# A change to a kernel

A Trainium2 kernel in Tile. Each change is traced through the code before it is run; then its result is given, and at the end why.

## The inputs

From the reference program:

~~~python
D_MODEL = 1024
BATCH = 1
SEQ = 1024
DEPTH = 2
N_MIXERS = 2
PLE_DIM = 256
CONV_DIM = D_MODEL
CONV_WIDTH = 31
HEAD_DIM = 64
HEADS_PER_GROUP = 8
DILATION_GROUPS = ((128, 1), (512, 4), (2048, 16))
N_GROUPS = len(DILATION_GROUPS)
QKV_DIM = N_GROUPS * HEADS_PER_GROUP * HEAD_DIM
ATTN_OUT_DIM = HEADS_PER_GROUP * HEAD_DIM
BLOCK = 128
ROPE_THETA = 500000.0
ROT_DIM = HEAD_DIM // 4
EPS = 1e-6
NEG_INF = -1e30
N_CONV_LAYERS = (DEPTH + 1) // 2
N_ATTN_LAYERS = DEPTH // 2
OUT_SCALE = (2.0 * DEPTH) ** -0.5
PLE_SCALE = 0.5
DEPTH_2 = 1
GRID_W = 64
NA_HEADS = 8
NA_HEAD_DIM = 64
NA_WIDTH = NA_HEADS * NA_HEAD_DIM
NA_ROWS = 8
NA_COLS = 16
RET_HEADS = 4
RET_QK_DIM = 64
RET_V_DIM = 2 * RET_QK_DIM
RET_QK_WIDTH = RET_HEADS * RET_QK_DIM
RET_V_WIDTH = RET_HEADS * RET_V_DIM
RET_CHUNK = 128
ROPE_BASE = 10000.0
MIX_WIDTH = NA_WIDTH + RET_V_WIDTH
IN_WIDTH = 3 * NA_WIDTH + 2 * RET_QK_WIDTH + 2 * RET_V_WIDTH
D_FF = 4 * D_MODEL
NEG = -1e30
F32 = jnp.float32
def setup_inputs(seed=0):
    out = dict(first_inputs(seed))
    for name, value in second_inputs(seed + 1).items():
        if name != "x":
            out[name + "_2"] = value
    return out
def setup_inputs(seed=0):
    import zlib
    import numpy as np
    out = dict(_drawn_inputs(seed))
    spreads = {}
    factors = {'norm_g': 8.0,
     'conv_dw_b': 6.37,
     'conv_ln_g': 8.0,
     'conv_ln_b': 8.0,
     'attn_q_norm': 8.0,
     'attn_k_norm': 8.0,
     'ple_norm_g': 64.0,
     'na_rpb_2': 200.0,
     'ret_norm_gain_2': 51.17,
     'norm_mix_2': 10.303,
     'norm_mlp_2': 51.744,
     'norm_final_2': 19.182}
    for name, (base, spread) in spreads.items():
        noise = np.random.default_rng([zlib.crc32(name.encode()), seed]).standard_normal(out[name].shape)
        drawn = base * np.exp(spread * noise) if base else spread * noise
        out[name] = __import__('jax').numpy.asarray(drawn.astype(out[name].dtype))
    for name, factor in factors.items():
        out[name] = (out[name] * factor).astype(out[name].dtype)
    return out
~~~

## The kernel

This version passes the check below. Parts that the changes do not touch are left out, as marked.

~~~python
import math
from contextlib import ExitStack
import numpy as np
import concourse.bass as bass
import concourse.tile as tile
from concourse import mybir
from concourse.masks import make_identity
F32 = mybir.dt.float32
FR = mybir.dt.float32r
BF = mybir.dt.bfloat16
I32 = mybir.dt.int32
AF = mybir.ActivationFunctionType
ALU = mybir.AluOpType
AX = mybir.AxisListType
PSUM = bass.MemoryType.PSUM
P = 128
S = 1024
D = 1024
KT = D // P
NT = S // P
EPS = 1e-6
NEG = -1e30
TAPS = 31
PAD = TAPS - 1
POOL_TAPS = 11
V_LG, V_LB, V_DB, N_VEC = range(4)
G_N0, G_P0, G_N1, G_P1, G_MIX, G_MLP, G_FIN = range(7)
class Kern:
    def __init__(self, tc, A):
        self.tc, self.nc, self.A = tc, tc.nc, A
        self.uid = 0
        self.w_size = 1024
        self.dma_rr = 0
    def nm(self, s):
        self.uid += 1
        return f"{s}_{self.uid}"
    def pool(self, ctx, name, side=None, space=None, bufs=1):
        kw = dict(name=name, bufs=bufs, reuse_waits="tile")
        if side is not None:
            kw["side"] = side
        if space is not None:
            kw["space"] = space
        return ctx.enter_context(self.tc.tile_pool(**kw))
    def t(self, pool, shape, dt, tag, bufs=1):
        return pool.tile(shape, dt, tag=tag, name=self.nm(tag), bufs=bufs)
    def split(self, hi, lo, src, hi_eng="act", lo_eng="dve"):
        nc = self.nc
        if hi_eng == "act":
            nc.scalar.activation(hi, src, AF.Copy)
        elif hi_eng == "dve":
            nc.vector.tensor_copy(hi, src)
        else:
            nc.gpsimd.tensor_copy(hi, src)
        eng = nc.vector if lo_eng == "dve" else nc.gpsimd
        eng.tensor_tensor(out=lo, in0=src, in1=hi.bitcast(F32), op=ALU.subtract)
    def mm(self, *shape):
        return self.t(self.psm, list(shape) or [P, 512], F32, "mm", 2)
    def tr(self, *shape):
        return self.t(self.psm, list(shape) or [P, 4, P], F32, "tr", 2)
    def split_ps(self, hi, lo, src, scale=1.0):
        self.nc.scalar.activation(hi, src, AF.Copy, scale=scale)
        if scale == 1.0:
            self.nc.vector.tensor_tensor(out=lo, in0=src, in1=hi.bitcast(F32), op=ALU.subtract)
        else:
            self.nc.vector.scalar_tensor_tensor(out=lo, in0=src, scalar=scale, in1=hi.bitcast(F32),
                                                op0=ALU.mult, op1=ALU.subtract)
    def wpieces(self, pool, src, kt, n, per=None, hi_eng="act", lo_eng="dve"):
        nc = self.nc
        per = per or max(1, self.w_size // n)
        got = []
        for k0 in range(0, kt, per):
            kk = min(per, kt - k0)
            st = self.t(pool, [P, self.w_size], F32, "ws", self.ws_bufs)
            nc.sync.dma_start(st[:, : kk * n], src[:, k0 * n : (k0 + kk) * n])
            hi = self.t(pool, [P, self.w_size], FR, "w", self.w_bufs)
            lo = self.t(pool, [P, self.w_size], FR, "w", self.w_bufs)
            self.split(hi[:, : kk * n], lo[:, : kk * n], st[:, : kk * n], hi_eng, lo_eng)
            for k in range(kk):
                got.append((hi[:, k * n : (k + 1) * n], lo[:, k * n : (k + 1) * n]))
        return got
    def mm3(self, out, stat, mov, first, last):
        nc = self.nc
        (sh, sl), (mh, ml) = stat, mov
        nc.tensor.matmul(out, sh, mh, start=first, stop=False)
        nc.tensor.matmul(out, sh, ml, start=False, stop=False)
        nc.tensor.matmul(out, sl, mh, start=False, stop=last)
    def rstd(self, pool, ssq, n, width, tag="rstd"):
        nc = self.nc
        r = self.t(pool, [P, n], F32, tag, 4)
        nc.gpsimd.tensor_scalar(out=r, in0=ssq, scalar1=1.0 / width, scalar2=EPS, op0=ALU.mult, op1=ALU.add)
        nc.gpsimd.tensor_tensor(out=r, in0=r, in1=self.mhalf[:, :n], op=ALU.pow)
        return r
    def gain(self, pool, n, bufs=2):
        g = self.t(pool, [P, D], F32, "gain", bufs)
        self.nc.scalar.dma_start(g, self.A["gains"][n : n + 1, :].to_broadcast([P, D]))
        return g
    def normed(self, pool, x, gain, bufs=2):
        nc = self.nc
        junk = self.t(pool, [P, D], BF, "junk", 1)
        ssq = self.t(pool, [P, 1], F32, "ssq", 4)
        nc.scalar.activation(junk, x, AF.Square, accum_out=ssq)
        r = self.rstd(pool, ssq, 1, D, "rx")
        h = self.t(pool, [P, D], F32, "h", bufs)
        nc.vector.scalar_tensor_tensor(out=h, in0=x, scalar=r, in1=gain, op0=ALU.mult, op1=ALU.mult)
        return h
    def turn(self, h, hi, lo):
        nc = self.nc
        kt = h.shape[1] // P
        for k0 in range(0, kt, 4):
            kk = min(4, kt - k0)
            pt = self.tr()
            for k in range(kk):
                nc.tensor.transpose(pt[:, k, :], h[:, (k0 + k) * P : (k0 + k + 1) * P], self.ident)
            self.split_ps(hi(k0, kk), lo(k0, kk), pt[:, :kk, :])
    def full_dst(self, T, i):
        def g(k, kk):
            return T[:, k, i * P : (i + 1) * P] if kk == 1 else T[:, k : k + kk, i * P : (i + 1) * P]
        return g
    def tile_dst(self, T):
        def g(k, kk):
            return T[:, k, :] if kk == 1 else T[:, k : k + kk, :]
        return g
    def newH(self):
        return (self.t(self.hpool, [P, KT, S], FR, "Hh"), self.t(self.hpool, [P, KT, S], FR, "Hl"))
    def norm_into(self, pool, x, H, i, gain):
        h = self.normed(pool, x, gain)
        self.turn(h, self.full_dst(H[0], i), self.full_dst(H[1], i))
    def setup(self, ctx):
        nc, A = self.nc, self.A
        c = self.pool(ctx, "const", side="left")
        self.cpool = c
        self.ident = self.t(c, [P, P], F32, "ident")
        make_identity(nc, self.ident)
        self.vec = self.t(c, [P, N_VEC * 8], F32, "vec")
        nc.sync.dma_start(self.vec, A["vec"])
        self.hpool = self.pool(ctx, "H", side="right")
        self.psm = self.pool(ctx, "psm", space=PSUM)
        self.mhalf = self.t(c, [P, 16], F32, "mhalf")
        nc.gpsimd.memset(self.mhalf, -0.5)
def ple_proj(K, l, pp, wp, pl):
    nc, A = K.nc, K.A
# ... lines 142 to 155 left out
def layer0_segment(K, x_in, x1, x2, pp, zt, sg):
    with ExitStack() as ctx:
        K.ws_bufs, K.w_bufs, K.w_size = 2, 16, 1024
        wp = K.pool(ctx, "w0", side="left")
        pl = K.pool(ctx, "l0", side="right")
        ps = K.pool(ctx, "ps0", space=PSUM)
        conv_part(K, x_in, zt, sg, pp, wp, pl, ps)
        return conv_out_part(K, x_in, zt, sg, pp, x1, x2, wp, pl, ps)
def conv_part(K, x_in, zt, sg, pp, wp, pl, ps):
    nc, A = K.nc, K.A
    H = K.newH()
# ... lines 167 to 173 left out
    def chan_gemm(w, n):
        out = K.mm()
        for k in range(KT):
            c = slice(n * 512, (n + 1) * 512)
            K.mm3(out, w[k], (H[0][:, k, c], H[1][:, k, c]), k == 0, k == KT - 1)
        return out
    ys = {}
    def ab(m):
        wb = K.wpieces(wp, A["conv_w_in"][8 + m], KT, P)
        wa = K.wpieces(wp, A["conv_w_in"][m], KT, P)
        y = K.t(pl, [P, PAD + S], F32, "y", 4)
        ys[m] = y
        nc.gpsimd.memset(y[:, :PAD], 0.0)
        for n in range(2):
            pb = chan_gemm(wb, n)
            sb = K.t(pl, [P, 512], F32, "sig", 3)
            nc.scalar.activation(sb, pb, AF.Sigmoid)
            pa = chan_gemm(wa, n)
            nc.vector.tensor_tensor(out=y[:, PAD + n * 512 : PAD + (n + 1) * 512], in0=pa, in1=sb, op=ALU.mult)
# ... lines 193 to 196 left out
        nv = TAPS - POOL_TAPS
# ... lines 198 to 216 left out
    def gate(m):
        w = K.wpieces(wp, A["conv_w_in"][16 + m], KT, P)
        for n in range(2):
            pg = chan_gemm(w, n)
            g = K.t(pl, [P, 512], F32, "sig", 3)
            nc.scalar.activation(g, pg, AF.Silu)
            nc.sync.dma_start(sg[m][:, n * 512 : (n + 1) * 512], g)
    todo = [(ab, m) for m in range(8)] + [(gate, m) for m in range(8)] + [(lambda l: ple_proj(K, l, pp, wp, pl), 0)]
# ... lines 225 to 233 left out
class TokPhase:
    def __init__(self, K, w_src, kt, prep, done, wp, pl, tags=("ah", "al")):
        self.K, self.w_src, self.kt, self.prep_f, self.done = K, w_src, kt, prep, done
        self.wp, self.pl, self.tags = wp, pl, tags
        self.act, self.w = {}, None
    def load(self):
        if self.w is None:
            self.w = [self.K.wpieces(self.wp, self.w_src[n], self.kt, 512) for n in range(2)]
    def prep(self, i):
        K = self.K
        hi, lo = [K.t(self.pl, [P, self.kt, P], FR, t, 2 if self.tags[0] != self.tags[1] else 4) for t in self.tags]
        self.act[i] = (hi, lo, self.prep_f(i, hi, lo))
    def gemm(self, i):
        K = self.K
        self.load()
        hi, lo, more = self.act.pop(i)
        outs = []
        for n in range(2):
            out = K.mm()
            for k in range(self.kt):
                K.mm3(out, (hi[:, k, :], lo[:, k, :]), self.w[n][k], k == 0, k == self.kt - 1)
            outs.append(out)
        self.done(i, outs, more)
def run_tok(phases, ahead=2, fill=None):
    seq = [(p, i) for p in phases for i in range(NT)]
    for n in range(min(ahead, len(seq))):
        seq[n][0].prep(seq[n][1])
    if fill is not None:
        fill()
    for n, (p, i) in enumerate(seq):
        p.load()
        if n + ahead < len(seq):
            q, j = seq[n + ahead]
            q.prep(j)
        p.gemm(i)
def ple_phase(K, l, x1, x2, pp, gcol, wp, pl, **kw):
    nc, A = K.nc, K.A
    gp, gn = K.gain(pl, G_P0 if l == 0 else G_P1), K.gain(pl, gcol)
    def prep(i, hi, lo):
        xi = K.t(pl, [P, D], F32, "x", 3)
        nc.sync.dma_start(xi, x1[i * P : (i + 1) * P, :])
        ppi = K.t(pl, [P, D], F32, "pp", 2)
        nc.sync.dma_start(ppi, pp[l][i * P : (i + 1) * P, :])
        h = K.normed(pl, xi, gp)
        K.turn(h, K.tile_dst(hi), K.tile_dst(lo))
        return xi, ppi
    def done(i, outs, more):
        xi, ppi = more
        for n, out in enumerate(outs):
            c = slice(n * 512, (n + 1) * 512)
            s = K.t(pl, [P, 512], F32, "sig", 3)
            nc.scalar.activation(s, out, AF.Sigmoid)
            nc.gpsimd.tensor_tensor(out=s, in0=s, in1=ppi[:, c], op=ALU.mult)
            nc.vector.tensor_tensor(out=xi[:, c], in0=xi[:, c], in1=s, op=ALU.add)
        nc.sync.dma_start(x2[i * P : (i + 1) * P, :], xi)
        if i == 0:
            ph.H = K.newH()
        K.norm_into(pl, xi, ph.H, i, gn)
    ph = TokPhase(K, A["ple_w_gate"][l], KT, prep, done, wp, pl, **kw)
    return ph
def residual(K, i, outs, x_old, x_new, pl):
    nc = K.nc
    xi = K.t(pl, [P, D], F32, "x", 3)
    nc.sync.dma_start(xi, x_old[i * P : (i + 1) * P, :])
    for n, out in enumerate(outs):
        c = slice(n * 512, (n + 1) * 512)
        nc.vector.tensor_tensor(out=xi[:, c], in0=out, in1=xi[:, c], op=ALU.add)
    if x_new is not None:
        nc.sync.dma_start(x_new[i * P : (i + 1) * P, :], xi)
    return xi
def conv_out_part(K, x_in, zt, sg, pp, x1, x2, wp, pl, ps):
    nc, A = K.nc, K.A
    def prep(i, hi, lo):
        z = K.t(pl, [P, KT, P], F32, "h", 2)
        g = K.t(pl, [P, KT, P], F32, "pp", 2)
        c = slice(i * P, (i + 1) * P)
        nc.sync.dma_start(z, zt.rearrange("m p t -> p m t")[:, :, c])
        nc.sync.dma_start(g, sg.rearrange("m p t -> p m t")[:, :, c])
        pt = K.t(ps, [P, KT, P], F32, "acc", 2)
        for m in range(KT):
            nc.tensor.transpose(pt[:, m, :], z[:, m, :], K.ident)
        st = K.t(pl, [P, 2, 6], F32, "st", 2)
        for n in range(2):
            nc.vector.bn_stats(st[:, n, :], pt[:, 4 * n : 4 * n + 4, :].rearrange("p a b -> p (a b)"))
        mv = K.t(pl, [P, 2], F32, "mv", 2)
        nc.vector.bn_aggr(mv, st.rearrange("p a b -> p (a b)"))
        r = K.rstd(pl, mv[:, 1:2], 1, 1.0, "rln")
        zn = K.t(pl, [P, KT, P], F32, "h", 2)
        nc.vector.tensor_scalar(out=zn, in0=pt, scalar1=mv[:, 0:1], scalar2=r,
                                op0=ALU.subtract, op1=ALU.mult)
        t = K.t(pl, [P, KT, P], F32, "x", 3)
        for k0 in range(0, KT, 4):
            pb = K.tr()
            for k in range(4):
                nc.tensor.transpose(pb[:, k, :], zn[:, k0 + k, :], K.ident)
            for k in range(4):
                m = k0 + k
                nc.scalar.activation(t[:, m, :], pb[:, k, :], AF.Silu,
                                     scale=K.vec[:, V_LG * 8 + m : V_LG * 8 + m + 1],
                                     bias=K.vec[:, V_LB * 8 + m : V_LB * 8 + m + 1])
        nc.vector.tensor_tensor(out=t, in0=t, in1=g, op=ALU.mult)
        K.split(hi, lo, t)
    def done(i, outs, more):
        residual(K, i, outs, x_in, x1, pl)
    def fill():
        ple_proj(K, 1, pp, wp, pl)
    a = TokPhase(K, A["conv_w_out"], KT, prep, done, wp, pl, tags=("y", "y"))
# ... lines 341 to 343 left out
DIL = (1, 4, 16)
ROT = 16
INV_FREQ = [float(v) for v in (np.float32(1.0) / np.power(np.float32(500000.0), np.arange(0, 16, 2, dtype=np.float32) / np.float32(16)))]
TWO_PI = 2.0 * math.pi
RND = 12582912.0
def two_pi_parts():
    a = np.float32(6.28125)
    b = np.float32(np.frombuffer((np.array([TWO_PI - float(a)], np.float32).view(np.uint32) & np.uint32(0xFFFFF000)).tobytes(), np.float32)[0])
    c = np.float32(TWO_PI - float(a) - float(b))
    return float(a), float(b), float(c)
def rope_tables(K, pl):
    nc, A = K.nc, K.A
# ... lines 356 to 383 left out
    TC = K.t(pl, [P, 24, 2, 16], F32, "TC")
    TS = K.t(pl, [P, 24, 2, 16], F32, "TS")
# ... lines 386 to 395 left out
def attn_segment(K, H, y_dram):
    nc, tc, A = K.nc, K.tc, K.A
    gdram = [[tc.dram_tile([S, 264], F32, name=f"go{g}{hh}") for hh in range(2)] for g in (1, 2)]
    gdram = {1: gdram[0], 2: gdram[1]}
    with ExitStack() as ctx:
        K.ws_bufs, K.w_bufs, K.w_size = 3, 20, 768
        wp = K.pool(ctx, "wC", side="left")
        pl = K.pool(ctx, "attn", side="right")
        ps = K.pool(ctx, "ps2", space=PSUM)
# ... lines 405 to 412 left out
        def stat(g, s):
            def f(T, k):
                if g == 2:
                    return T[:, k, s : S : 8]
                if g == 1:
                    return T[:, k, s // 2 + 512 * (s % 2) : 512 * (s % 2 + 1) : 4]
                return T[:, k, s * P : (s + 1) * P]
            return lambda k: (f(H[0], k), f(H[1], k))
        def stage_a(c, g, hh, s, w):
# ... lines 422 to 439 left out
            V = K.t(pl, [P, 4, P], FR, "V", 4)
# ... lines 441 to 460 left out
        def stage_b(c, g, hh, s, cur, prev):
# ... lines 462 to 475 left out
            if g == 0:
                G = K.t(pl, [P, 3, 264], F32, "G0", 2)
# ... lines 478 to 537 left out
        steps = [(g, hh, s) for g in (2, 1, 0) for hh in range(2) for s in range(NT)]
        ws = {}
        def weights(g, hh):
            if (g, hh) not in ws:
                ws.clear()
                ws[(g, hh)] = K.wpieces(wp, A["attn_w_qkv"][g * 2 + hh], KT, 768, per=1)
            return ws[(g, hh)]
        def run_a(n):
            g, hh, s = steps[n]
            r = stage_a(c, g, hh, s, weights(g, hh))
            c["n"] += 1
            return r
        done = {0: run_a(0)}
        for n, (g, hh, s) in enumerate(steps):
# ... lines 552 to 555 left out
            done.pop(n - 1, None)
def attn_out_segment(K, H, y_dram, pp, x2, x3, x4):
    nc, A = K.nc, K.A
    with ExitStack() as ctx:
        K.ws_bufs, K.w_bufs, K.w_size = 3, 17, 1024
        wp = K.pool(ctx, "wD", side="left")
        pl = K.pool(ctx, "tok1", side="right")
        wg = K.wpieces(wp, A["attn_w_gate"], KT, 512)
        def prep(i, hi, lo):
            y = K.t(pl, [P, 512], F32, "h", 2)
            t = slice(i * P, (i + 1) * P)
            nc.sync.dma_start(y, y_dram[t, :])
            out = K.mm()
            for k in range(KT):
                K.mm3(out, (H[0][:, k, t], H[1][:, k, t]), wg[k], k == 0, k == KT - 1)
            g = K.t(pl, [P, 512], F32, "sig", 3)
            nc.scalar.activation(g, out, AF.Silu)
            nc.vector.tensor_tensor(out=y, in0=y, in1=g, op=ALU.mult)
            K.turn(y, K.tile_dst(hi), K.tile_dst(lo))
        def done(i, outs, more):
            residual(K, i, outs, x2, x3, pl)
# ... lines 577 to 580 left out
NA_BAND = (0, 8, 24, 32)
def decay_tables(K, pl):
    nc, A = K.nc, K.A
    z = K.t(pl, [P, 8], F32, "z")
    nc.sync.dma_start(z, A["decay"])
    cv = K.t(pl, [P, 4], F32, "cvec")
    nc.sync.dma_start(cv, A["ret_idx"])
    diff = K.t(pl, [P, 2, P], F32, "diff")
    nc.sync.dma_start(diff, A["ret_diff"])
    e = K.t(pl, [P, 8], F32, "dec_e")
    nc.scalar.activation(e, z, AF.Exp)
    ts = lambda out, a, s1, s2, o0, o1: nc.vector.tensor_scalar(out=out, in0=a, scalar1=s1, scalar2=s2, op0=o0, op1=o1)
    tt = lambda out, a, b, op: nc.vector.tensor_tensor(out=out, in0=a, in1=b, op=op)
    new = lambda n: K.t(pl, [P, 8], F32, n)
    es, s, s2, a, b, m = new("es"), new("ss"), new("s2"), new("sa"), new("sb8"), new("sm")
    nc.vector.tensor_scalar(out=es, in0=e, scalar1=0.5, scalar2=None, op0=ALU.min)
    ts(a, es, -1.0, 2.0, ALU.mult, ALU.add)
    nc.vector.reciprocal(a, a)
    tt(s, es, a, ALU.mult)
    tt(s2, s, s, ALU.mult)
    nc.vector.memset(a, 1.0 / 19.0)
    for n in range(17, 0, -2):
        tt(a, a, s2, ALU.mult)
        nc.vector.tensor_scalar(out=a, in0=a, scalar1=1.0 / n, scalar2=None, op0=ALU.add)
    tt(a, a, s, ALU.mult)
    nc.vector.tensor_scalar(out=a, in0=a, scalar1=-2.0, scalar2=None, op0=ALU.mult)
    ts(b, e, -1.0, 1.0, ALU.mult, ALU.add)
    nc.vector.tensor_scalar(out=b, in0=b, scalar1=1e-30, scalar2=None, op0=ALU.max)
    nc.scalar.activation(b, b, AF.Ln)
    nc.vector.tensor_scalar(out=m, in0=e, scalar1=0.5, scalar2=None, op0=ALU.is_gt)
    lg = new("lg")
    tt(b, b, a, ALU.subtract)
    tt(b, b, m, ALU.mult)
    tt(lg, a, b, ALU.add)
    DT = K.t(pl, [P, 4, P], F32, "DT")
    for h in range(4):
        nc.vector.tensor_scalar(out=DT[:, h, :], in0=diff[:, 1, :], scalar1=lg[:, 4 + h : 5 + h], scalar2=None, op0=ALU.mult)
        nc.vector.scalar_tensor_tensor(out=DT[:, h, :], in0=diff[:, 0, :], scalar=lg[:, h : h + 1], in1=DT[:, h, :],
                                       op0=ALU.mult, op1=ALU.add)
    nc.scalar.activation(DT, DT, AF.Exp)
    nc.vector.tensor_scalar(out=DT, in0=DT, scalar1=0.125, scalar2=None, op0=ALU.mult)
    xi = K.t(pl, [P, 4, 2], F32, "xi")
    ze = K.t(pl, [P, 4, 2], F32, "ze")
    cd = K.t(pl, [P, 4], F32, "cd")
    for d in range(2):
        l = lg[:, 4 * d : 4 * d + 4]
        nc.vector.tensor_scalar(out=xi[:, :, d], in0=l, scalar1=cv[:, d : d + 1], scalar2=None, op0=ALU.mult)
        nc.vector.tensor_scalar(out=ze[:, :, d], in0=l, scalar1=cv[:, 2 + d : 3 + d], scalar2=None, op0=ALU.mult)
        nc.vector.tensor_scalar(out=cd[64 * d : 64 * d + 64, :], in0=lg[64 * d : 64 * d + 64, 4 * d : 4 * d + 4],
                                scalar1=128.0, scalar2=None, op0=ALU.mult)
    nc.scalar.activation(xi, xi, AF.Exp)
    nc.scalar.activation(ze, ze, AF.Exp)
    nc.vector.tensor_scalar(out=ze, in0=ze, scalar1=0.125, scalar2=None, op0=ALU.mult)
    nc.scalar.activation(cd, cd, AF.Exp)
    return DT, xi, ze, cd
def mix_segment(K, H, mix):
    nc, tc, A = K.nc, K.tc, K.A
    nvd = tc.dram_tile([S, 8, P], FR, name="nvd")
    nqd = tc.dram_tile([4, 2, 2, P, S], FR, name="nqd")
    with ExitStack() as ctx:
        K.ws_bufs, K.w_bufs, K.w_size = 2, 9, 1024
        wp = K.pool(ctx, "wE", side="left")
        ev = K.pool(ctx, "ev", side="left")
        ps = K.pool(ctx, "ps4", space=PSUM)
        w = {}
        def tok_gemm(name, i):
            if name not in w:
                w[name] = K.wpieces(wp, A[name], KT, 512)
            out = K.mm()
            t = slice(i * P, (i + 1) * P)
            for k in range(KT):
                K.mm3(out, (H[0][:, k, t], H[1][:, k, t]), w[name][k], k == 0, k == KT - 1)
            return out
        def nv(i):
            out = tok_gemm("w_in2_nv", i).rearrange("p (h d) -> p h d", h=8)
            v = K.t(ev, [P, 8, 2, 64], FR, "ev", 2)
            K.split_ps(v[:, :, 0, :], v[:, :, 1, :], out)
            nc.gpsimd.dma_start(nvd[i * P : (i + 1) * P], v.rearrange("p h x d -> p h (x d)"))
        def nqk(pr, which, n):
            name = f"nqk{pr}{which}"
            if name not in w:
                w[name] = K.wpieces(wp, A["w_in2_nqk"][which * 4 + pr], KT, P)
            c = slice(n * 512, (n + 1) * 512)
            out = K.mm()
            for k in range(KT):
                K.mm3(out, w[name][k], (H[0][:, k, c], H[1][:, k, c]), k == 0, k == KT - 1)
            e = K.t(ev, [P, 2, 512], FR, "ev", 2)
            if which == 0:
                v = lambda x: e[:, x, :].rearrange("p (b r c) -> p b r c", b=4, r=8)
                K.split_ps(v(0), v(1), out.rearrange("p (r b c) -> p b r c", r=8, b=4))
            else:
                K.split_ps(e[:, 0, :], e[:, 1, :], out, 0.125)
            nc.gpsimd.dma_start(nqd[pr, which].rearrange("x p t -> p x t")[:, :, c], e)
        todo = [(nv, (i,)) for i in range(NT)] + [(nqk, (pr, wh, n)) for pr in range(4) for wh in range(2) for n in range(2)]
        def fill(n):
            for _ in range(min(n, len(todo))):
                f, a = todo.pop(0)
                f(*a)
        with ExitStack() as c2:
            retention(K, mix, tok_gemm, fill, K.pool(c2, "ret", side="right"), ps)
        fill(len(todo))
        with ExitStack() as c2:
            neighbourhood(K, mix, nvd, nqd, K.pool(c2, "na", side="right"), ps)
def retention(K, mix, tok_gemm, fill, pl, ps):
    nc, tc, A = K.nc, K.tc, K.A
    DT, xi, ze, cd = decay_tables(K, pl)
    cs = K.t(pl, [P, 2, NT, 32], F32, "cs")
    nc.sync.dma_start(cs, A["ret_trig"])
    vd = tc.dram_tile([NT, P, 4, 2, P], FR, name="rvd")
    qk = [None] * NT
    kv = [None] * NT
    for i in range(NT):
        out = tok_gemm("w_in2_rqk", i)
        raw = K.t(pl, [P, 8, 64], F32, "raw", 2)
        nc.scalar.activation(raw, out.rearrange("p (h d) -> p h d", h=8), AF.Copy)
        r = K.t(pl, [P, 8, 64], F32, "rqk", NT)
        c = cs[:, 0, i, :].unsqueeze(1).to_broadcast([P, 8, 32])
        s = cs[:, 1, i, :].unsqueeze(1).to_broadcast([P, 8, 32])
        tt = K.t(pl, [P, 2, 8, 32], F32, "kz", 2)
        t1, t2 = tt[:, 0], tt[:, 1]
        g = nc.gpsimd
        g.tensor_tensor(out=t1, in0=raw[:, :, 32:64], in1=s, op=ALU.mult)
        g.tensor_tensor(out=r[:, :, 0:32], in0=raw[:, :, 0:32], in1=c, op=ALU.mult)
# ... lines 704 to 707 left out
        qk[i] = r
    for i in range(NT):
        out = tok_gemm("w_in2_rv", i).rearrange("p (h d) -> p h d", h=4)
        v = K.t(pl, [P, 4, 2, P], FR, "rVs", 2)
        K.split_ps(v[:, :, 0, :], v[:, :, 1, :], out)
# ... lines 713 to 737 left out
    def zeros():
        z = K.t(pl, [P, 4, P], F32, "raw", 2)
        nc.gpsimd.memset(z, 0.0)
        return z
    fill(2)
    for i in range(NT):
        v = K.t(pl, [P, 4, 2, P], FR, "rVs", 2)
        nc.gpsimd.dma_start(v, vd[i])
        qx = K.t(pl, [P, 4, 2, 64], F32, "kz", 2)
        nc.gpsimd.tensor_tensor(out=qx, in0=qk[i][:, 0:4, :].unsqueeze(2).to_broadcast([P, 4, 2, 64]),
                                in1=xi.unsqueeze(3).to_broadcast([P, 4, 2, 64]), op=ALU.mult)
        th = K.t(pl, [P, 8, P], FR, "rth", 2)
        tl = K.t(pl, [P, 8, P], FR, "rtl", 2)
        for half, src in ((0, qk[i].rearrange("p h d -> p (h d)")), (1, qx.rearrange("p h d e -> p (h d e)"))):
            pt = K.tr()
            for j in range(4):
                nc.tensor.transpose(pt[:, j, :], src[:, j * P : (j + 1) * P], K.ident)
            K.split_ps(th[:, 4 * half : 4 * half + 4, :], tl[:, 4 * half : 4 * half + 4, :], pt)
        sp = [K.t(ps, [P, 2, P], F32, "s", 2) for _ in range(2)]
        for j in range(2):
            for a in range(2):
                r = slice(64 * a, 64 * a + 64)
                K.mm3(sp[a][:, j, :], (th[r, 2 + j, :], tl[r, 2 + j, :]), (th[r, j, :], tl[r, j, :]), True, True)
        sd = K.t(pl, [P, 4, P], F32, "raw", 2)
        for a in range(2):
            nc.vector.tensor_tensor(out=sd[:, a::2, :], in0=sp[a], in1=DT[:, a::2, :], op=ALU.mult)
        sh = K.t(pl, [P, 4, P], FR, "rsh", 2)
        sl = K.t(pl, [P, 4, P], FR, "rsl", 2)
        K.split(sh, sl, sd)
        stt = K.t(pl, [P, 4, 2, P], FR, "Sst", 2)
        for d, src in enumerate((kv[i - 1] if i > 0 else zeros(), kv[i + 1] if i + 1 < NT else zeros())):
            rows = slice(64 * d, 64 * d + 64)
            K.split(stt[rows, :, 0, :], stt[rows, :, 1, :], src[rows], lo_eng="pool")
        r = K.t(pl, [P, 4, P], F32, "rr", 2)
        for hp in range(2):
            o = K.t(ps, [P, 2, 2, P], F32, "o", 2)
            for a in range(2):
                h = 2 * hp + a
                nc.tensor.matmul(o[:, a], sh[:, h, :], v[:, h, :, :], start=True, stop=False)
                nc.tensor.matmul(o[:, a, 0, :], sl[:, h, :], v[:, h, 0, :], start=False, stop=False)
                nc.tensor.matmul(o[:, a], th[:, 4 + h, :], stt[:, h, :, :], start=False, stop=False)
                nc.tensor.matmul(o[:, a, 0, :], tl[:, 4 + h, :], stt[:, h, 0, :], start=False, stop=True)
            hs = slice(2 * hp, 2 * hp + 2)
            nc.scalar.activation(r[:, hs, :], o[:, :, 1, :], AF.Copy)
            nc.vector.tensor_tensor(out=r[:, hs, :], in0=o[:, :, 0, :], in1=r[:, hs, :], op=ALU.add)
        mv = K.t(pl, [P, 4, 2], F32, "rmv", 2)
        for h in range(4):
            b = K.t(pl, [P, 6], F32, "rbn", 2)
            nc.vector.bn_stats(b, r[:, h, :])
            nc.vector.bn_aggr(mv[:, h, :], b)
        rs = K.rstd(pl, mv[:, :, 1], 4, 1.0, "rrs")
        for h in range(4):
            nc.vector.tensor_scalar(out=r[:, h, :], in0=r[:, h, :], scalar1=mv[:, h, 0:1], scalar2=rs[:, h : h + 1],
                                    op0=ALU.subtract, op1=ALU.mult)
        nc.sync.dma_start(mix[i * P : (i + 1) * P, 512:1024], r)
        fill(3)
def neighbourhood(K, mix, nvd, nqd, pl, ps):
    nc, tc, A = K.nc, K.tc, K.A
    mixv = mix.rearrange("(r c) f -> r c f", c=64)
    vv = nvd.rearrange("(b r c) h e -> r c b (h e)", b=4, r=4)
    def load(pr):
        qk = []
        for which in range(2):
            t = [K.t(pl, [P, S], FR, "nqk", 8) for _ in range(2)]
            for x in range(2):
                nc.gpsimd.dma_start(t[x], nqd[pr, which, x])
            qk.append(t)
        VB = K.t(pl, [P, 4, 4, 2 * P], FR, "VB", 2)
        for cb in range(4):
            for row in range(4):
                lo = NA_BAND[cb]
                nc.gpsimd.dma_start(VB[32 * row : 32 * row + 32, cb],
                                    vv[row, lo : lo + 32, :, 2 * pr * P : 2 * (pr + 1) * P])
        return qk, VB
    def attend(pr, got):
        ((qh, ql), (kh, kl)), VB = got
        for ab in range(2):
            bias = []
            for a in range(2):
                b = K.t(pl, [P, 3, 384], F32, "bias", 3)
                nc.sync.dma_start(b, A["na_bias"][2 * pr + a, :, ab])
                bias.append(b)
            for cb in range(4):
                lo = NA_BAND[cb]
                o = K.t(ps, [P, 2, P], F32, "o", 2)
                og = K.t(pl, [P, 2, 64], F32, "no", 2)
                for a in range(2):
                    r = slice(64 * a, 64 * a + 64)
                    qv = lambda T: T[r, (4 * ab + cb) * P : (4 * ab + cb + 1) * P]
                    kv = lambda T: T[r].rearrange("p (r c) -> p r c", c=64)[:, 4 * ab : 4 * ab + 12, lo : lo + 32]
                    sp = K.t(ps, [P, 384], F32, "s", 2)
                    K.mm3(sp, (qv(qh), qv(ql)), (kv(kh), kv(kl)), True, True)
                    pe = K.t(pl, [P, 384], F32, "npe", 3)
                    ms = K.t(pl, [P, 2], F32, "nms", 4)
                    nc.vector.tensor_tensor_reduce(out=pe, in0=sp, in1=bias[a][:, (0, 1, 1, 2)[cb], :], scale=-1.0, scalar=3e38,
                                                   op0=ALU.add, op1=ALU.min, accum_out=ms[:, 0:1])
                    nc.scalar.activation(pe, pe, AF.Exp, scale=-1.0, bias=ms[:, 0:1], accum_out=ms[:, 1:2])
                    pt = K.tr(P, 3, P)
                    for b in range(3):
                        nc.tensor.transpose(pt[:, b, :], pe[:, b * P : (b + 1) * P], K.ident)
                    Th = K.t(pl, [P, 3, P], FR, "nTh", 2)
                    Tl = K.t(pl, [P, 3, P], FR, "nTl", 2)
                    K.split_ps(Th, Tl, pt)
                    for b in range(3):
                        vb = VB[:, cb, ab + b, a * P : (a + 1) * P]
                        nc.tensor.matmul(o[:, a, :], Th[:, b, :], vb, start=b == 0, stop=False)
                        nc.tensor.matmul(o[:, a, 0:64], Tl[:, b, :], vb[:, 0:64], start=False, stop=b == 2)
                    rd = K.t(pl, [P, 1], F32, "nrd", 4)
                    nc.vector.reciprocal(rd, ms[:, 1:2])
                    nc.scalar.activation(og[:, a, :], o[:, a, 64:128], AF.Copy, scale=rd)
                    nc.vector.scalar_tensor_tensor(out=og[:, a, :], in0=o[:, a, 0:64], scalar=rd, in1=og[:, a, :],
                                                   op0=ALU.mult, op1=ALU.add)
                nc.sync.dma_start(mixv[8 * ab : 8 * ab + 8, 16 * cb : 16 * cb + 16, pr * P : (pr + 1) * P], og)
    got = load(0)
    for pr in range(4):
        nxt = load(pr + 1) if pr < 3 else None
        attend(pr, got)
        got = nxt
def mix_out_segment(K, H2, mix, x4, x5):
    nc, A = K.nc, K.A
    with ExitStack() as ctx:
        K.ws_bufs, K.w_bufs, K.w_size = 2, 16, 1024
        wp = K.pool(ctx, "wF", side="left")
        pl = K.pool(ctx, "tok2", side="right")
        rg = K.t(pl, [P, 512], F32, "rgain")
        nc.scalar.dma_start(rg, A["ret_gain"])
        w = K.wpieces(wp, A["w_in2_rg"], KT, 512)
        gs = []
        for i in range(NT):
            t = slice(i * P, (i + 1) * P)
            out = K.mm()
            for k in range(KT):
                K.mm3(out, (H2[0][:, k, t], H2[1][:, k, t]), w[k], k == 0, k == KT - 1)
            g = K.t(pl, [P, 512], F32, "gs", NT)
            nc.scalar.activation(g, out, AF.Silu)
            nc.gpsimd.tensor_tensor(out=g, in0=g, in1=rg, op=ALU.mult)
            gs.append(g)
        gm = K.gain(pl, G_MLP, 1)
        H = K.newH()
        def prep(i, hi, lo):
            y = K.t(pl, [P, D], F32, "y", 2)
            nc.sync.dma_start(y, mix[i * P : (i + 1) * P, :])
            nc.vector.tensor_tensor(out=y[:, 512:1024], in0=y[:, 512:1024], in1=gs[i], op=ALU.mult)
            K.turn(y, K.tile_dst(hi), K.tile_dst(lo))
        def done(i, outs, more):
            xi = residual(K, i, outs, x4, x5, pl)
            K.norm_into(pl, xi, H, i, gm)
        run_tok([TokPhase(K, A["w_out2"], KT, prep, done, wp, pl)])
    return H
def mlp_segment(K, x5, H, out):
    nc, tc, A = K.nc, K.tc, K.A
    with ExitStack() as ctx:
        K.ws_bufs, K.w_bufs, K.w_size = 3, 12, 1024
        wp = K.pool(ctx, "wG", side="left")
        pl = K.pool(ctx, "mlp", side="right")
        ps = K.pool(ctx, "ps6", space=PSUM)
        xs = []
        for i in range(NT):
            xi = K.t(pl, [P, D], F32, "xres", NT)
            nc.sync.dma_start(xi, x5[i * P : (i + 1) * P, :])
            xs.append(xi)
        gf = K.gain(pl, G_FIN, 1)
        NF = 4096 // P
        def up(f):
            w = K.wpieces(wp, A["w_up"][f], KT, P)
            uh = K.t(pl, [P, S], FR, "uh", 4)
            ul = K.t(pl, [P, S], FR, "ul", 4)
            for n in range(2):
                c = slice(n * 512, (n + 1) * 512)
                o = K.mm()
                for k in range(KT):
                    K.mm3(o, w[k], (H[0][:, k, c], H[1][:, k, c]), k == 0, k == KT - 1)
                r = K.t(pl, [P, 512], F32, "relu", 2)
                nc.scalar.activation(r, o, AF.Relu)
# ... lines 912 to 914 left out
        def down(us, f0):
            ws = [K.wpieces(wp, A["w_down"][f0 + j], 1, D)[0] for j in range(len(us))]
            for i in range(NT):
                for n in range(2):
                    c = slice(n * 512, (n + 1) * 512)
                    o = K.t(ps, [P, 512], F32, "acc", 4)
                    for j, (uh, ul) in enumerate(us):
                        t = slice(i * P, (i + 1) * P)
                        K.mm3(o, (uh[:, t], ul[:, t]), (ws[j][0][:, c], ws[j][1][:, c]), j == 0, j == len(us) - 1)
                    nc.vector.tensor_tensor(out=xs[i][:, c], in0=o, in1=xs[i][:, c], op=ALU.add)
# ... lines 925 to 936 left out
def dump(K, src, out):
    with ExitStack() as c2:
        pl = K.pool(c2, "dump", side="right")
        for i in range(NT):
            o = K.t(pl, [P, D], F32, "o", 2)
            K.nc.sync.dma_start(o[:, :src.shape[1]], src[i * P : (i + 1) * P, :])
            K.nc.sync.dma_start(out[i * P : (i + 1) * P, :src.shape[1]], o[:, :src.shape[1]])
def first_norm(K, x, gcol):
    H = K.newH()
    with ExitStack() as c:
        pl = K.pool(c, "norm", side="right")
        gcol = K.gain(pl, gcol)
        for i in range(NT):
            xi = K.t(pl, [P, D], F32, "x", 2)
            K.nc.scalar.dma_start(xi, x[i * P : (i + 1) * P, :])
            K.norm_into(pl, xi, H, i, gcol)
    return H
def program(tc, A, out, upto=99, start=0):
    K = Kern(tc, A)
    def dram(name, shape):
        return tc.dram_tile(shape, F32, name=name)
    with ExitStack() as ctx:
        K.setup(ctx)
        x0 = A["x"]
        pp = [dram(f"pp{l}", [S, D]) for l in range(2)]
        x1, x2, x3, x4 = [dram(f"x{j}", [S, D]) for j in range(1, 5)]
        y = dram("y", [S, 512])
        if start == 0:
            zt, sg = dram("zt", [KT, P, S]), dram("sg", [KT, P, S])
            H1 = layer0_segment(K, x0, x1, x2, pp, zt, sg)
            if upto == 0:
                return dump(K, x2, out)
        if start == 1:
            H1 = first_norm(K, x0, G_N1)
        if start <= 1:
            attn_segment(K, H1, y)
            if upto == 1:
                return dump(K, y, out)
            H2 = attn_out_segment(K, H1, y, pp, x2, x3, x4)
        if start == 2:
            H2 = first_norm(K, x0, G_MIX)
            x4 = x0
        mix = dram("mix", [S, D])
        if start <= 2:
            mix_segment(K, H2, mix)
            if upto == 2:
                return dump(K, mix, out)
            x5 = dram("x5", [S, D])
            H3 = mix_out_segment(K, H2, mix, x4, x5)
        else:
            H3 = first_norm(K, x0, G_MLP)
            x5 = x0
        mlp_segment(K, x5, H3, out)
def chunked(w, n):
    k, m = w.shape
    return np.ascontiguousarray(
        w.reshape(k // P, P, m // n, n).transpose(2, 1, 0, 3).reshape(m // n, P, (k // P) * n))
def cols(v):
    return np.asarray(v).reshape(8, P).T
def token_order(g, s):
    p = np.arange(P)
    if g == 0:
        return P * s + p
    if g == 1:
        return s // 2 + 4 * (P * (s % 2) + p)
    return s + 8 * p
def host(inp):
    inp = {k: np.asarray(v) for k, v in inp.items()}
    a = {}
    a["x"] = np.ascontiguousarray(inp["x"][0])
    a["p"] = np.ascontiguousarray(inp["p"][:, 0])
    a["vec"] = np.ascontiguousarray(np.concatenate(
        [cols(inp["conv_ln_g"][0]), cols(inp["conv_ln_b"][0]), cols(inp["conv_dw_b"][0])], axis=1))
    a["gains"] = np.stack([inp["norm_g"][0], inp["ple_norm_g"][0], inp["norm_g"][1], inp["ple_norm_g"][1],
                           inp["norm_mix_2"][0], inp["norm_mlp_2"][0], inp["norm_final_2"]])
    a["dw"] = np.ascontiguousarray(inp["conv_dw"][0].reshape(TAPS, 8, P).transpose(2, 1, 0).reshape(P, 8 * TAPS))
    a["conv_w_in"] = chunked(inp["conv_w_in"][0], P)
    a["conv_w_out"] = chunked(inp["conv_w_out"][0], 512)
    a["ple_w_proj"] = np.stack([chunked(inp["ple_w_proj"][l], 512) for l in range(2)])
    a["ple_w_gate"] = np.stack([chunked(inp["ple_w_gate"][l], 512) for l in range(2)])
    w = inp["attn_w_in"][0]
    qkv = w[:, :4608].reshape(D, 3, 3, 2, 256)
    a["attn_w_qkv"] = np.concatenate(
        [chunked(np.ascontiguousarray(qkv[:, :, g, hh].reshape(D, 768)), 768) for g in range(3) for hh in range(2)])
    a["attn_w_gate"] = chunked(w[:, 4608:], 512)[0]
    a["attn_w_out"] = chunked(inp["attn_w_out"][0], 512)
    a["qk_gain"] = np.ascontiguousarray(np.broadcast_to(
        np.stack([inp["attn_q_norm"][0], inp["attn_k_norm"][0]])[None], (P, 2, 64)))
    pos = inp["positions"][0]
    order = np.stack([token_order(g, s) for g in range(3) for s in range(NT)], axis=1)
    a["pos"] = np.ascontiguousarray(pos[order])
    p = np.arange(P)
    cur = np.where(p[:, None] >= p[None], 0.0, NEG)
    prev = np.where(p[:, None] <= p[None], 0.0, NEG)
    a["mask01"] = np.concatenate([prev, cur, prev], axis=1).astype(np.float32)
    a["mask2"] = np.where((p[:, None] - p[None]) % 2 == 0, cur, NEG).astype(np.float32)
    w = inp["w_in_2"][0]
    a["w_in2_nqk"] = chunked(np.ascontiguousarray(w[:, :1024]), P)
    a["w_in2_nv"] = chunked(np.ascontiguousarray(w[:, 1024:1536]), 512)[0]
    a["w_in2_rqk"] = chunked(np.ascontiguousarray(w[:, 1536:2048]), 512)[0]
    a["w_in2_rv"] = chunked(np.ascontiguousarray(w[:, 2048:2560]), 512)[0]
    a["w_in2_rg"] = chunked(np.ascontiguousarray(w[:, 2560:3072]), 512)[0]
    a["w_out2"] = chunked(inp["w_out_2"][0], 512)
    a["w_up"] = chunked(inp["w_up_2"][0], P)
    a["w_down"] = chunked(inp["w_down_2"][0], D).reshape(P, 32, D).transpose(1, 0, 2).copy()
    rows = lambda v: np.ascontiguousarray(np.broadcast_to(np.asarray(v)[None], (P, v.shape[0])))
    a["ret_gain"] = rows(inp["ret_norm_gain_2"][0])
    a["decay"] = rows(np.concatenate([inp["ret_decay_fwd_2"][0], inp["ret_decay_bwd_2"][0]]))
    i = np.arange(P, dtype=np.float32)
    a["ret_idx"] = np.stack([i + 1, P - i, P - 1 - i, i], axis=1).astype(np.float32)
    d = i[None] - i[:, None]
# ... lines 1048 to 1050 left out
    trig = np.stack([np.cos(ang), np.sin(ang)]).astype(np.float32)
    a["ret_trig"] = np.ascontiguousarray(trig.reshape(2, NT, P, 32).transpose(2, 0, 1, 3))
    rpb = np.pad(inp["na_rpb_2"][0], ((0, 0), (0, 1), (0, 1)), constant_values=NEG)
    qr, qc = np.arange(P) // 16, np.arange(P) % 16
    kr, kc = np.arange(384) // 32, np.arange(384) % 32
    tiles = []
    for ab in range(2):
        for cb in (0, 1, 3):
            r, c = 8 * ab + qr, 16 * cb + qc
            rs, c0 = np.clip(r - 4, 0, 8), np.clip(c - 8, 0, 48)
            rk, ck = 4 * ab + kr, NA_BAND[cb] + kc
            ok = ((rk[None] >= rs[:, None]) & (rk[None] < rs[:, None] + 8)
                  & (ck[None] >= c0[:, None]) & (ck[None] < c0[:, None] + 16))
            dr = np.where(ok, rk[None] - r[:, None] + 7, 15)
            dc = np.where(ok, ck[None] - c[:, None] + 15, 31)
            tiles.append(rpb[:, dr, dc])
    a["na_bias"] = np.ascontiguousarray(np.stack(tiles, axis=2).reshape(8, P, 2, 3, 384))
    return a
def kernel(**inputs):
    import concourse.bacc as bacc
    from concourse.bass_utils import run_bass_kernel_spmd
    arrays = {"in_" + k: v for k, v in host(inputs).items()}
    nc = bacc.Bacc("TRN2", target_bir_lowering=False, num_devices=1)
    A = {n[3:]: nc.dram_tensor(n, a.shape, mybir.dt.from_np(a.dtype), kind="ExternalInput").ap()
         for n, a in arrays.items()}
    out = nc.dram_tensor("out", (S, D), F32, kind="ExternalOutput").ap()
    with tile.TileContext(nc, schedule_with_timeline_sim=True) as tc:
        program(tc, A, out)
    r = run_bass_kernel_spmd(nc, [arrays], core_ids=[0])
    return r.results[0]["out"].reshape(1, S, D)
~~~

## The check

Each version is built for the chip and then run in the instruction-level simulator with its race detector on. The run must end, and the outputs must be finite and agree with the reference within bounds. A version can fail by a data race, a semaphore race, a deadlock, NaN or inf, wrong values, a read of memory that it has not written, or a refusal by the build. The simulator fills memory that was never written with NaN and refuses most reads of bytes that still belong to an earlier tile. Tile gives a tile its slot at its first write; tiles of one tag take their slots in the order in which the code first writes them, while other ready work may be reordered; a deadlock over slots is found when the kernel is built.

## Change 1, to the kernel above

~~~diff
--- before.py
+++ after.py
@@ -633,7 +633,7 @@
     nc.vector.tensor_scalar(out=ze, in0=ze, scalar1=0.125, scalar2=None, op0=ALU.mult)
     nc.scalar.activation(cd, cd, AF.Exp)
     return DT, xi, ze, cd
-def mix_segment(K, H, mix):
+def mix_segment(K, H, mix, sgd):
     nc, tc, A = K.nc, K.tc, K.A
     nvd = tc.dram_tile([S, 8, P], FR, name="nvd")
     nqd = tc.dram_tile([4, 2, 2, P, S], FR, name="nqd")
@@ -671,7 +671,18 @@
             else:
                 K.split_ps(e[:, 0, :], e[:, 1, :], out, 0.125)
             nc.gpsimd.dma_start(nqd[pr, which].rearrange("x p t -> p x t")[:, :, c], e)
-        todo = [(nv, (i,)) for i in range(NT)] + [(nqk, (pr, wh, n)) for pr in range(4) for wh in range(2) for n in range(2)]
+        def rgate(i):
+            out = tok_gemm("w_in2_rg", i)
+            if "gain" not in w:
+                w["gain"] = K.t(ev, [P, 512], F32, "rgain")
+                nc.sync.dma_start(w["gain"], A["ret_gain"])
+            g = K.t(ev, [P, 512], F32, "ev", 2)
+            nc.scalar.activation(g, out, AF.Silu)
+            nc.gpsimd.tensor_tensor(out=g, in0=g, in1=w["gain"], op=ALU.mult)
+            nc.sync.dma_start(sgd[i * P : (i + 1) * P, :], g)
+        nqks = [[(nqk, (pr, wh, n)) for wh in range(2) for n in range(2)] for pr in range(4)]
+        rgs = [(rgate, (i,)) for i in range(NT)]
+        todo = [(nv, (i,)) for i in range(NT)] + nqks[0]
         def fill(n):
             for _ in range(min(n, len(todo))):
                 f, a = todo.pop(0)
@@ -679,8 +690,10 @@
         with ExitStack() as c2:
             retention(K, mix, tok_gemm, fill, K.pool(c2, "ret", side="right"), ps)
         fill(len(todo))
+        plan = [dict(zip((1, 2, 3, 4, 6, 7), nqks[1] + rgs[0:2])), dict(zip((1, 2, 3, 4, 6, 7), nqks[2] + rgs[2:4])),
+                dict(zip((1, 2, 3, 4, 6), nqks[3] + rgs[4:5])), dict(zip((1, 3, 5), rgs[5:8]))]
         with ExitStack() as c2:
-            neighbourhood(K, mix, nvd, nqd, K.pool(c2, "na", side="right"), ps)
+            neighbourhood(K, mix, nvd, nqd, plan, K.pool(c2, "na", side="right"), ps)
 def retention(K, mix, tok_gemm, fill, pl, ps):
     nc, tc, A = K.nc, K.tc, K.A
     DT, xi, ze, cd = decay_tables(K, pl)
@@ -768,7 +781,7 @@
         for d, src in enumerate((kv[i - 1] if i > 0 else zeros(), kv[i + 1] if i + 1 < NT else zeros())):
             rows = slice(64 * d, 64 * d + 64)
             K.split(stt[rows, :, 0, :], stt[rows, :, 1, :], src[rows], lo_eng="pool")
-        r = K.t(pl, [P, 4, P], F32, "rr", 2)
+        r = K.t(pl, [P, 4, P], F32, "rr", 1)
         for hp in range(2):
             o = K.t(ps, [P, 2, 2, P], F32, "o", 2)
             for a in range(2):
@@ -790,8 +803,8 @@
             nc.vector.tensor_scalar(out=r[:, h, :], in0=r[:, h, :], scalar1=mv[:, h, 0:1], scalar2=rs[:, h : h + 1],
                                     op0=ALU.subtract, op1=ALU.mult)
         nc.sync.dma_start(mix[i * P : (i + 1) * P, 512:1024], r)
-        fill(3)
-def neighbourhood(K, mix, nvd, nqd, pl, ps):
+        fill(2 if i < 5 else 0)
+def neighbourhood(K, mix, nvd, nqd, plan, pl, ps):
     nc, tc, A = K.nc, K.tc, K.A
     mixv = mix.rearrange("(r c) f -> r c f", c=64)
     vv = nvd.rearrange("(b r c) h e -> r c b (h e)", b=4, r=4)
@@ -811,6 +824,7 @@
         return qk, VB
     def attend(pr, got):
         ((qh, ql), (kh, kl)), VB = got
+        nxt = None
         for ab in range(2):
             bias = []
             for a in range(2):
@@ -819,6 +833,12 @@
                 bias.append(b)
             for cb in range(4):
                 lo = NA_BAND[cb]
+                step = 4 * ab + cb
+                if step in plan[pr]:
+                    f, args = plan[pr][step]
+                    f(*args)
+                if step == 5 and pr < 3:
+                    nxt = load(pr + 1)
                 o = K.t(ps, [P, 2, P], F32, "o", 2)
                 og = K.t(pl, [P, 2, 64], F32, "no", 2)
                 for a in range(2):
@@ -828,7 +848,7 @@
                     sp = K.t(ps, [P, 384], F32, "s", 2)
                     K.mm3(sp, (qv(qh), qv(ql)), (kv(kh), kv(kl)), True, True)
                     pe = K.t(pl, [P, 384], F32, "npe", 3)
-                    ms = K.t(pl, [P, 2], F32, "nms", 4)
+                    ms = K.t(pl, [P, 3], F32, "nms", 4)
                     nc.vector.tensor_tensor_reduce(out=pe, in0=sp, in1=bias[a][:, (0, 1, 1, 2)[cb], :], scale=-1.0, scalar=3e38,
                                                    op0=ALU.add, op1=ALU.min, accum_out=ms[:, 0:1])
                     nc.scalar.activation(pe, pe, AF.Exp, scale=-1.0, bias=ms[:, 0:1], accum_out=ms[:, 1:2])
@@ -842,42 +862,30 @@
                         vb = VB[:, cb, ab + b, a * P : (a + 1) * P]
                         nc.tensor.matmul(o[:, a, :], Th[:, b, :], vb, start=b == 0, stop=False)
                         nc.tensor.matmul(o[:, a, 0:64], Tl[:, b, :], vb[:, 0:64], start=False, stop=b == 2)
-                    rd = K.t(pl, [P, 1], F32, "nrd", 4)
+                    rd = ms[:, 2:3]
                     nc.vector.reciprocal(rd, ms[:, 1:2])
                     nc.scalar.activation(og[:, a, :], o[:, a, 64:128], AF.Copy, scale=rd)
                     nc.vector.scalar_tensor_tensor(out=og[:, a, :], in0=o[:, a, 0:64], scalar=rd, in1=og[:, a, :],
                                                    op0=ALU.mult, op1=ALU.add)
                 nc.sync.dma_start(mixv[8 * ab : 8 * ab + 8, 16 * cb : 16 * cb + 16, pr * P : (pr + 1) * P], og)
+        return nxt
     got = load(0)
     for pr in range(4):
-        nxt = load(pr + 1) if pr < 3 else None
-        attend(pr, got)
-        got = nxt
-def mix_out_segment(K, H2, mix, x4, x5):
+        got = attend(pr, got)
+def mix_out_segment(K, mix, sgd, x4, x5):
     nc, A = K.nc, K.A
     with ExitStack() as ctx:
         K.ws_bufs, K.w_bufs, K.w_size = 2, 16, 1024
         wp = K.pool(ctx, "wF", side="left")
         pl = K.pool(ctx, "tok2", side="right")
-        rg = K.t(pl, [P, 512], F32, "rgain")
-        nc.scalar.dma_start(rg, A["ret_gain"])
-        w = K.wpieces(wp, A["w_in2_rg"], KT, 512)
-        gs = []
-        for i in range(NT):
-            t = slice(i * P, (i + 1) * P)
-            out = K.mm()
-            for k in range(KT):
-                K.mm3(out, (H2[0][:, k, t], H2[1][:, k, t]), w[k], k == 0, k == KT - 1)
-            g = K.t(pl, [P, 512], F32, "gs", NT)
-            nc.scalar.activation(g, out, AF.Silu)
-            nc.gpsimd.tensor_tensor(out=g, in0=g, in1=rg, op=ALU.mult)
-            gs.append(g)
         gm = K.gain(pl, G_MLP, 1)
         H = K.newH()
         def prep(i, hi, lo):
             y = K.t(pl, [P, D], F32, "y", 2)
             nc.sync.dma_start(y, mix[i * P : (i + 1) * P, :])
-            nc.vector.tensor_tensor(out=y[:, 512:1024], in0=y[:, 512:1024], in1=gs[i], op=ALU.mult)
+            g = K.t(pl, [P, 512], F32, "gs", 2)
+            nc.sync.dma_start(g, sgd[i * P : (i + 1) * P, :])
+            nc.vector.tensor_tensor(out=y[:, 512:1024], in0=y[:, 512:1024], in1=g, op=ALU.mult)
             K.turn(y, K.tile_dst(hi), K.tile_dst(lo))
         def done(i, outs, more):
             xi = residual(K, i, outs, x4, x5, pl)
@@ -976,13 +984,13 @@
         if start == 2:
             H2 = first_norm(K, x0, G_MIX)
             x4 = x0
-        mix = dram("mix", [S, D])
+        mix, sgd = dram("mix", [S, D]), dram("sgd", [S, 512])
         if start <= 2:
-            mix_segment(K, H2, mix)
+            mix_segment(K, H2, mix, sgd)
             if upto == 2:
                 return dump(K, mix, out)
             x5 = dram("x5", [S, D])
-            H3 = mix_out_segment(K, H2, mix, x4, x5)
+            H3 = mix_out_segment(K, mix, sgd, x4, x5)
         else:
             H3 = first_norm(K, x0, G_MLP)
             x5 = x0
~~~

### Trace

1. The diff, hunk by hunk.
 - `mix_segment` takes `sgd`.
 - `rgate(i)` is added: weights `w_in2_rg` through `tok_gemm` (tag "w"), an "mm" PSUM tile, a new "rgain" tile and an "ev" tile in `ev`, and a store to `sgd`.
 - `todo` shrinks to 8 `nv` and 4 `nqk`.
 - `plan` places the other 12 `nqk` and 8 `rgate` calls in `neighbourhood`.
 - Retention: tag "rr" goes from 2 buffers to 1, and `fill(3)` becomes `fill(2 if i < 5 else 0)`.
 - `attend` runs a planned call per step, and `load(pr + 1)` moves to step 5.
 - "nms" becomes [P, 3], and `rd` becomes `ms[:, 2:3]`, dropping "nrd".
 - `mix_out_segment` loses the gate GEMM, reads `sgd` into "gs" with 2 buffers, and no longer needs `H2`.
 - `program` makes the DRAM tile `sgd` [S, 512].

2. Signatures and names. `mix_segment(K, H2, mix, sgd)`, `mix_out_segment(K, mix, sgd, x4, x5)` and `neighbourhood(K, mix, nvd, nqd, plan, ...)` agree with their definitions. `w["gain"]` holds a tile in a dict otherwise keyed by weight names, and no weight is called "gain". It is written by a DMA before the multiply reads it. The GpSimd multiply works on `g` and `w["gain"]`, both SBUF, so the rule that GpSimd cannot touch PSUM is kept. The Silu reads PSUM on ScalarE, which is allowed.

3. Fill counts. The printed calls are `fill(2)`, then five calls of `fill(2)` for i = 0..4, giving 12. `todo` holds 8 + 4 = 12 items. Any remainder is taken by `fill(len(todo))`. Lines 713 to 737 of `retention` are left out, but that final call covers either case. Hence `nvd` and pair 0 of `nqd` are issued before `load(0)`.

4. Does `load(pr + 1)` at step 5 read unwritten DRAM? For pr = 0, `zip((1, 2, 3, 4, 6, 7), nqks[1] + rgs[0:2])` puts nqk(1,0,0), (1,0,1), (1,1,0), (1,1,1) at steps 1 to 4. All four quarters of `nqd[1]` precede the load at step 5. Pair 1 does this for `nqks[2]`, and pair 2 for `nqks[3]`. Pair 3 has `rgs[5:8]` at 1, 3, 5 and no load. The rgate calls number 2 + 2 + 1 + 3 = 8, so `sgd` is complete by code order.

5. Tags in the loads. "nqk" has 8 slots and each load makes 4 tiles; "VB" has 2 and each load makes 1. Two pairs fit. The loads wait only on slots of pair pr - 1, whose readers all come earlier. "ms" is a local of each `a` pass with 4 slots; column 2 is written by the reciprocal and read by the next two instructions. This closes.

6. SBUF during `neighbourhood` is near the limit, so in bytes per partition:
 - const 512 + 96 + 64 = 672
 - H 65536
 - ws 2 × 4096 = 8192
 - w 9 × 4096 = 36864
 - ev 2 × 4096 + 2048 = 10240
 - nqk 32768, VB 32768, bias 13824, no 1024, npe 4608
 - nms 4 × 32 = 128 if each tile is rounded to 32 bytes
 - nTh and nTl 6144

 The left and H part is 121504 and the "na" part is 91264, together 212768. The Trainium skill's SBUF page gives about 208 KiB usable, 212992 bytes. The sum fits narrowly. In retention, `ev` gains 2048 and "rr" loses 2048, so the total is unchanged.

7. "rr" with one slot: is there a cycle? Tile i+1's `r` is first written by the ScalarE copy out of `o`, after tile i's store to `mix`. That store needs only tile i's own statistics and normalisation. The wait points backwards, so it costs overlap only.

8. Slots of tag "w". `K.ws_bufs, K.w_bufs, K.w_size = 2, 9, 1024` is untouched. For `w_in2_rg`, `wpieces(wp, A[name], KT, 512)` has per = 1024 // 512 = 2, so 4 pieces of hi and lo: 8 tiles. For an `nqk` weight, per = 1024 // 128 = 8, so 1 piece: 2 tiles. Does any moment need more than 9 live?
 - Pair 0, steps 1 to 4: nqk10 takes 2 and nqk11 takes 2. The `nv` weights are past their last reader. This fits.
 - Pair 0, step 6: rgate(0) finds "w_in2_rg" absent and fills 8 slots. Step 7: rgate(1) reuses them through `if name not in w`.
 - Pair 1, step 1: nqk(2, 0, 0) finds "nqk20" absent and asks for hi and lo. The 8 gate tiles are still held, because rgate(2) to rgate(7) read the same cached tiles; rgate(7) is at pair 3, step 5. One slot is free. hi takes it; lo is the tenth tile.

9. Could the scheduler escape by running rgate(2) to rgate(7) first? They need no new "w" tile. They do need "mm" tiles: `return self.t(self.psm, ..., "mm", 2)`, first written in code order. The four outputs of nqk(2, …) at pair 1, steps 1 to 4, come ahead of rgate(2)'s output. With two "mm" slots, outputs of nqk(2,0,0) and nqk(2,0,1) can at most begin with `matmul(out, sh, mh, start=first, ...)`. Their third product, `matmul(out, sl, mh, ...)`, needs the lo tile. Neither output can be evacuated, so nqk(2,1,0) gets no "mm" slot and rgate(2) none after it. The "w" order holds nqk21's tiles behind nqk20's lo as well.

10. The cycle is therefore: nqk20's lo waits for a slot released after rgate(7); rgate(7) waits for its "mm" tile; that waits for the outputs of nqk(2,0,·), which wait for nqk20's lo. The earlier code avoided this, since all 8 `nv` calls preceded every `nqk` in `todo` and each cached 8-tile weight was finished before the next set took its slots.

11. Remaining places. In `mix_out_segment`, "gs" has 2 slots; `prep` loads one and multiplies it at once, so no wait reaches forward. "gain" and "y" are as before. `newH` waits on readers of the old H, all of them in earlier segments. The "ev" slots hold a 2048-byte tile inside a 4096-byte slot, released by the store to `sgd`. None of these adds a fault.

12. Weighing. The space sum fits narrowly, and the DRAM order and tag "nms" close. The "w" demand of 8 + 2 = 10 against 9 slots holds on every schedule, and the "mm" order shuts the only way around it. The forecast is that the build finds a deadlock over slots at the first `nqk` of pair 1's plan, before any simulation.

Verdict before the run: it deadlocks (chance of passing: 3 in 100).

### Result

The version deadlocked.

~~~text
DeadlockException: Deadlock detected!
Tile w_3085_16059 (needed by I-16061, InstTensorTensor from kernel.py::55) is waiting for a slot of tag 'w' of pool 'wE' (bufs=9); all of that tag's slots are held by w_3023_15811, w_3024_15812, w_3026_15817, w_3027_15818, w_3029_15823, w_3030_15824, w_3032_15829, w_3033_15830, w_3084_16058.
Tile ws_3222_16699 (needed by I-16700, InstDMACopy from kernel.py::74) is waiting for a slot of tag 'ws' of pool 'wE' (bufs=2); all of that tag's slots are held by ws_3083_16056, ws_3118_16226.
Tile bias_3277_16959 (needed by I-16960, InstDMACopy from kernel.py::832) is waiting for a slot of tag 'bias' of pool 'na' (bufs=3); all of that tag's slots are held by bias_3206_16642, bias_3207_16644, bias_3276_16957.
If the tiles on a line above must be live at the same time, raise bufs= for their tag or give some of them another tag.
  line 1085, in kernel: with tile.TileContext(nc, schedule_with_timeline_sim=True) as tc:
~~~

## Trying a fix

Steps 8 to 10 found this fault: w_3085_16059 is nqk20's lo, w_3084_16058 its hi, and the other eight holders of the 9 "w" slots are the gate weights. A repair must place every nqk call before rgate(0), since a tenth slot would overrun SBUF.

~~~diff
--- before.py
+++ after.py
@@ -691,6 +691,6 @@
             retention(K, mix, tok_gemm, fill, K.pool(c2, "ret", side="right"), ps)
         fill(len(todo))
-        plan = [dict(zip((1, 2, 3, 4, 6, 7), nqks[1] + rgs[0:2])), dict(zip((1, 2, 3, 4, 6, 7), nqks[2] + rgs[2:4])),
-                dict(zip((1, 2, 3, 4, 6), nqks[3] + rgs[4:5])), dict(zip((1, 3, 5), rgs[5:8]))]
+        plan = [dict(zip((1, 2, 3, 4, 6, 7), nqks[1] + nqks[2][0:2])), dict(zip((1, 2, 3, 4, 6, 7), nqks[2][2:4] + nqks[3])),
+                dict(zip((1, 2, 3, 4, 6), rgs[0:5])), dict(zip((1, 3, 5), rgs[5:8]))]
         with ExitStack() as c2:
             neighbourhood(K, mix, nvd, nqd, plan, K.pool(c2, "na", side="right"), ps)
~~~

All 12 nqk calls now end in pair 1, so the eight gate tiles take slots whose readers came earlier, and nothing asks for "w" afterwards. nqd[1], nqd[2] and nqd[3] are each complete in code order before their load at step 5, and all eight gate calls remain. No bytes are added. The remaining risk is a second fault that the deadlock hid. Chance of passing: 88 in 100.

The patched version passed the check.

The run confirms that every nqk call ahead of rgate(0) ends the deadlock, though the patched version was not run on a chip. It cures the fault and keeps the calls per step, but gives up gate work in pairs 0 and 1. "A repair must place every nqk call before rgate(0)" is too strong: gate weights cut into column halves, 4 tiles each, could be another place to mend, if all eight gate calls finish with one half before the other is loaded.

## Why change 1 failed

The deciding rule is Tile's slot order, seen in the code and the message: tiles of one tag are first written in code order, and a cached set holds its slots until its last reader, here rgate(7), which cannot run before nqk20's lo is written. Before the change, all eight `nv` calls preceded every nqk call, and the gate weights lived in pool `wF`, where no nqk call followed them.

On a chip. The build stops while the instructions are being ordered, so no program exists and nothing reaches a chip.

The trace in hindsight. The forecast was right. Steps 8 and 9 decided it and hold: step 8 named lo as the tile left out, and step 9 closed the escape through "mm" order, which the message does not list and which rests on the code. The fill count in step 3 leaned partly on left-out retention lines, but `fill(len(todo))` covers them. The failing run's message names neither the narrow SBUF sum of step 6 nor the single "rr" slot of step 7. The patched version changes neither and passed, so both were accepted as part of the whole; the margin itself was not measured.

To carry over. When a cached weight set is spread among other work that draws on the same tag, add the tiles held from its first to its last reader to those of each call in between, and compare with bufs. Then check whether another tag's code order, here "mm", stops the last reader from running ahead.
